# A change to a kernel

A Trainium2 kernel in raw Bass. Each change is traced through the code before it is run; then its result is given, and at the end why.

## The inputs

From the reference program:

~~~python
D_MODEL = 1024
BATCH = 1
SEQ = 128
DEPTH = 2
DEC_BATCH = 1
DEC_SEQ = 256
PAST_LEN = 128
GRID_W = 64
N_EVEN = (DEPTH + 1) // 2
N_ODD = DEPTH // 2
NA_HEADS = 8
NA_HD = 64
NA_W = NA_HEADS * NA_HD
NA_WIN_R = 8
NA_WIN_C = 16
FN_GROUPS = 4
FN_GW = 128
FN_W = FN_GROUPS * FN_GW
MIX0_IN = 3 * NA_W + FN_W
MIX0_OUT = NA_W + FN_W
HG_HEADS = 8
HG_DK = 128
HG_DV = 128
HG_KW = HG_HEADS * HG_DK
HG_VW = HG_HEADS * HG_DV
MIX1_IN = 3 * HG_KW + 2 * HG_VW
HG_CHUNK = 32
D_FF = 2816
N_SUB = 3
N_MOD = 3 * N_SUB
Q_BLOCK = 128
EPS = 1e-6
kernel_name = 'hybrid_natten_fnet_hgrn2_prefix_step'
_drawn_inputs = setup_inputs
def setup_inputs(seed: int = 0) -> dict:
    key = jax.random.key(seed)
    ks = jax.random.split(key, 20)
    nrm = lambda k, shape, s: jax.random.normal(k, shape, jnp.float32) * s
    return {
        'x_prompt': nrm(ks[0], (BATCH, SEQ, D_MODEL), 1.0),
        'x_sample': nrm(ks[1], (DEC_BATCH, DEC_SEQ, D_MODEL), 1.0),
        'cache_k': nrm(ks[2], (DEC_BATCH, N_EVEN, PAST_LEN, NA_HEADS, NA_HD), 1.0),
        'cache_v': nrm(ks[3], (DEC_BATCH, N_EVEN, PAST_LEN, NA_HEADS, NA_HD), 1.0),
        'state_hgrn': nrm(ks[4], (DEC_BATCH, N_ODD, 2, HG_HEADS, HG_DK, HG_DV), 0.5),
        'c': nrm(ks[5], (DEC_BATCH, D_MODEL), 1.0),
        'c_ctx': nrm(ks[6], (D_MODEL,), 1.0),
        'ada_w': nrm(ks[7], (DEPTH, D_MODEL, N_MOD * D_MODEL), 0.5 * D_MODEL ** -0.5),
        'ada_b': nrm(ks[8], (DEPTH, N_MOD * D_MODEL), 0.01),
        'norm_g': 1.0 + nrm(ks[9], (DEPTH, N_SUB, D_MODEL), 0.01),
        'ffn_w1': nrm(ks[10], (DEPTH, 2, D_MODEL, 2 * D_FF), D_MODEL ** -0.5),
        'ffn_w2': nrm(ks[11], (DEPTH, 2, D_FF, D_MODEL), D_FF ** -0.5),
        'mix0_w_in': nrm(ks[12], (N_EVEN, D_MODEL, MIX0_IN), D_MODEL ** -0.5),
        'mix0_w_out': nrm(ks[13], (N_EVEN, MIX0_OUT, D_MODEL), MIX0_OUT ** -0.5),
        'na_rpb': nrm(ks[14], (N_EVEN, NA_HEADS, 2 * NA_WIN_R - 1, 2 * NA_WIN_C - 1), 0.02),
        'mix1_w_in': nrm(ks[15], (N_ODD, D_MODEL, MIX1_IN), D_MODEL ** -0.5),
        'mix1_w_out': nrm(ks[16], (N_ODD, HG_VW, D_MODEL), HG_VW ** -0.5),
        'hg_lb_logits': nrm(ks[17], (DEPTH, 2, HG_KW), 1.0),
        'hg_norm_g': 1.0 + nrm(ks[18], (N_ODD, HG_DV), 0.01),
        'norm_f': 1.0 + nrm(ks[19], (D_MODEL,), 0.01),
    }
def setup_inputs(seed=0):
    import zlib
    import numpy as np
    out = dict(_drawn_inputs(seed))
    spreads = {}
    factors = {'cache_k': 3.006, 'norm_g': 5.409, 'na_rpb': 21.652, 'hg_norm_g': 54.905, 'norm_f': 31.187}
    for name, (base, spread) in spreads.items():
        noise = np.random.default_rng([zlib.crc32(name.encode()), seed]).standard_normal(out[name].shape)
        drawn = base * np.exp(spread * noise) if base else spread * noise
        out[name] = __import__('jax').numpy.asarray(drawn.astype(out[name].dtype))
    for name, factor in factors.items():
        out[name] = (out[name] * factor).astype(out[name].dtype)
    return out
~~~

## The kernel

This version passes the check below. Parts that the changes do not touch are left out, as marked.

~~~python
from contextlib import ExitStack
import numpy as np
import concourse.bass as bass
from concourse import mybir
F32 = mybir.dt.float32
F32R = mybir.dt.float32r
ALU = mybir.AluOpType
ACT = mybir.ActivationFunctionType
AX = mybir.AxisListType.X
P = 128
D = 1024
KT = D // P
# ... lines 13 to 18 stand in the diff
FT = DFF // P
HALF = FT // 2
NMOD = 9
GRID_W, ROWS = 64, 4
HEADS, HD = 8, 64
# ... lines 24 to 26 left out
SLOTS = 6
HG_HEADS = 8
# ... lines 29 to 41 left out
BW = P // COL_GROUPS
# ... lines 43 to 82 left out
STAGES = [("ffn", 0, 0), ("mix0", 0, 1), ("ffn", 0, 2), ("ffn", 1, 0), ("mix1", 1, 1), ("ffn", 1, 2)]
N_CHUNKS = {"ffn": FT + 2 * KT, "mix0": 12, "mix1": 24}
# ... lines 85 to 100 left out
BASE = [sum(N_CHUNKS[k] for k, _, _ in STAGES[:s]) for s in range(len(STAGES) + 1)]
def chunk_size(n):
    for s, (kind, _, _) in enumerate(STAGES):
        if BASE[s] <= n < BASE[s + 1]:
            return HALF * P if kind == "ffn" and n - BASE[s] >= FT else KT * 256
    return 0
def build(nc, x_prompt, x_sample, cache_k, cache_v, state_hgrn, c, c_ctx, ada_w, ada_b, norm_g,
# ... lines 108 to 110 left out
    n_stages = len(STAGES)
    total_chunks = BASE[n_stages]
    with ExitStack() as ctx:
        def sb(name, shape, dt=F32, stack=ctx):
            return stack.enter_context(nc.sbuf_tensor(name, shape, dt))
        def sem(name):
            return ctx.enter_context(nc.semaphore(name))
        ps = [ctx.enter_context(nc.psum_tensor(f"bank{i}", [P, 512], F32)) for i in range(8)]
        w_raw = [sb(f"w_raw{i}", [P, KT * 256]) for i in range(2)]
# ... lines 120 to 128 stand in the diff
        ada = [sb(f"ada{i}", [P, KT // 2, 256]) for i in range(2)]
        acc = sb("acc", [P, 2, 256])
        asum = sb("asum", [P, 4])
        cst = sb("cst", [P, C_KEEP])
        vrow = sb("vrow", [P, 2, P])
        vt = sb("vt", [P, 2 * P])
        cond = sb("cond", [P, KT, 32])
        prm = sb("prm", [P, DEPTH * NMOD * KT, 2])
        mod_a = sb("mod_a", [P, KT, 2])
        hgate = sb("hgate", [P, KT, 2])
        rr = sb("rr", [P, 2 * TB])
        warm = sb("warm", [P, 1])
        lb = sb("lb", [P, 6, 2 * HG_HEADS])
        same = sb("same", [P, IN_BLOCK, BW], mybir.dt.uint8)
        gg_base = nc.sbuf_base
        gg = sb("gg", [P, FT, 2, T], F32R)
# ... lines 145 to 147 left out
        silu_a = [sb(f"silu_a{i}", [P, T]) for i in range(2)]
        g_raw = [sb(f"g_raw{i}", [P, T]) for i in range(2)]
        rbs = sb("rbs", [P, T])
        sab = sb("sab", [P, 2, 2, 2])
# ... lines 152 to 159 left out
        vtok = at("vtok", [P, TB, NAW])
        fT = at("fT", [P, 4, T])
        bias = at("bias", [P, HEADS, SLOTS, GRID_W])
# ... lines 163 to 173 left out
        ab = xf[:, :, :].rearrange("p k t -> p (k t)").rearrange("p (b g c) -> p b g c", b=TB, g=4)
# ... lines 175 to 215 left out
        s_used = sem("w_used")
# ... lines 217 to 238 left out
        s_ms = sem("mean_ready")
        s_rs = sem("root_ready")
# ... lines 241 to 243 left out
        s_xs = sem("x_of_prompt_scaled")
        s_mod = sem("mod_ready")
        s_mh = sem("raw_hi_ready")
        s_ml = sem("raw_lo_ready")
# ... lines 248 to 253 stand in the diff
        s_sa = sem("silu_ready")
        s_gm = sem("g_ready")
        s_gh = sem("gh_ready")
        s_gl = sem("gl_ready")
# ... lines 258 to 312 left out
        RAW_ENTRY = {s: i for i, s in enumerate([s for s in range(1, n_stages) if STAGES[s][0] == "ffn"])}
# ... lines 314 to 347 left out
        def both_ways(t, h, at, lv):
            w = 1 << lv
            first = t[:, 0, h, at:at + BW]
# ... lines 351 to 369 left out
        def _(sp):
# ... lines 371 to 404 left out
            def load_mix0():
                sp.wait_ge(s_used, BASE[1])
# ... lines 407 to 409 left out
                for half in range(2):
                    for head in range(HEADS):
# ... lines 412 to 414 left out
                        sp.dma_start(bias[half * GRID_W:(half + 1) * GRID_W, head, :, :], src).then_inc(s_rpb, 16)
# ... lines 416 to 425 left out
            for s, (kind, layer, j) in enumerate(STAGES):
                n0 = BASE[s]
                if kind == "ffn":
                    w1, w2 = ffn_w1[layer, j // 2], ffn_w2[layer, j // 2]
                    first = 1 if s == 0 else 0
# ... lines 431 to 461 left out
        def _(pool):
# ... lines 463 to 475 left out
            def load_pairs(s):
                first, end = pair_at[s] + 1, min(pair_at[s] + n_pairs[s] + 1, n_all)
# ... lines 478 to 500 left out
            def block_products(pair):
# ... lines 502 to 506 left out
                for lv in range(LEVELS):
                    for d in range(2):
                        t = block_total(pair, d, lv).rearrange("p (n two) -> p n two", two=2)
                        ins = nc.gpsimd.tensor_tensor(block_total(pair, d, lv + 1), t[:, :, 0], t[:, :, 1], ALU.mult)
                    ins.then_inc(s_tot, 1)
                    pool.wait_ge(s_tot, LEVELS * pair + lv + 1)
            for s in range(2, n_stages):
                if STAGES[s][0] == "ffn":
# ... lines 515 to 524 left out
        def _(act):
            def split_hi(n, half_n, slot, size):
                act.wait_ge(s_raw[slot], 32 * half_n + 32)
                nc.scalar.activation(w_hi[slot][:, 0:size], w_raw[slot][:, 0:size], ACT.Copy).then_inc(s_hi, 1)
# ... lines 529 to 533 left out
            nc.scalar.activation(lb[:, 1:3, :], lb[:, 1:3, :], ACT.Exp).then_inc(s_lbe, 1)
            def squares(m, a, b):
                for k in range(a, b):
                    if m and k == KT - 1:
                        act.wait_ge(s_xg, m)
                        nc.scalar.activation(xf[:, k, 0:NP_], x[:, k, 0:NP_], ACT.Square)
                        act.wait_ge(s_x, 8 * m + k + 1)
                        nc.scalar.activation(xf[:, k, NP_:T], x[:, k, NP_:T], ACT.Square).then_inc(s_sq, 1)
# ... lines 542 to 548 stand in the diff
                    act.wait_ge(s_mod, m + 2)
                    nc.scalar.activation(xh[:, :, T:TX], prm[:, prm_tile(m, 0):prm_tile(m, 0) + KT, :], ACT.Copy)
                act.wait_ge(s_x, 8 * m + k + 1)
                for cnd, a, b in GROUPS:
                    last = nc.scalar.activation(xh[:, k, a:b], x[:, k, a:b], ACT.Copy, scale=mod_a[:, k, cnd:cnd + 1])
                last.then_inc(s_mh, 1)
            def raw_tiles(m, a, b):
                for k in range(a, b):
                    squares(m, k, k + 1)
                    if m in RAW_ENTRY:
                        raw_hi(m, k)
            def shifted(m, k):
                for cnd, a, b in GROUPS:
                    last = nc.scalar.activation(xh[:, k, a:b], xf[:, k, a:b], ACT.Identity,
# ... lines 563 to 575 stand in the diff
                if m in RAW_ENTRY:
                    raw_norm(m)
                    return
                if m == 0:
                    squares(0, 0, KT - 1)
                squares(m, KT - 1, KT)
                act.wait_ge(s_ms, m + 1)
                nc.scalar.activation(rr[:, :], ps[6][:, 0:2 * TB], ACT.Sqrt, bias=lb[:, 5, 0:1]).then_inc(s_rs, 1)
                if m == n_stages:
                    return
                if m:
                    act.wait_ge(s_used, BASE[m])
                    n = BASE[m] + 1
                    split_hi(n, n // 2, n % 2, chunk_size(n))
                for k in range(KT):
                    if m == 0 and k % 4 == 0:
                        if k:
                            split_hi(0, 0, 0, chunk_size(0))
                        act.wait_ge(s_ada, 4 + k)
                    for cnd, a, b in GROUPS:
# ... lines 596 to 599 left out
                        last = nc.scalar.activation(xh[:, k, a:b], xf[:, k, a:b], ACT.Identity,
                                                    bias=prm[:, prm_tile(m, 0) + k, cnd:cnd + 1])
                    last.then_inc(s_xh, 1)
                if m == 0:
                    split_hi(1, 0, 1, chunk_size(1))
            def ffn(s):
                n0, g0 = BASE[s], gh0[s]
                def w1_tile(cc, slot, cbase, size):
                    n = n0 + cc
                    act.wait_ge(s_used, n + 1)
                    nc.scalar.activation(silu_a[slot][:, :], ps[2 * slot][:, 0:T], ACT.Silu).then_inc(s_sa, 1)
                    split_hi(n + 2, n0 // 2 + cbase + 1, slot, size)
                    act.wait_ge(s_gm, g0 + cc + 1)
                    nc.scalar.activation(gg[:, bass.ds(cc, 1), 0, :].rearrange("p a t -> p (a t)"),
                                         g_raw[slot][:, :], ACT.Copy).then_inc(s_gh, 1)
                def entry():
# ... lines 616 to 621 stand in the diff
                        last.then_inc(s_sa, 1)
                    def next_weights(slot):
                        act.wait_ge(s_used, n0 + slot + 1)
                        split_hi(n0 + slot + 2, n0 // 2 + 1, slot, KT * 256)
                    def gated_hi(slot):
                        act.wait_ge(s_gm, g0 + slot + 1)
                        nc.scalar.activation(gg[:, slot, 0, :], g_raw[slot][:, :], ACT.Copy).then_inc(s_gh, 1)
                    def normed_hi(k):
                        act.wait_ge(s_xr, 8 * m + k + 1)
                        if k < KT - 1:
                            act.wait_ge(s_xrd, (KT - 1) * RAW_ENTRY[s] + k + 1)
                        else:
                            act.wait_ge(s_used, n0 + 2)
                        shifted(m, k)
                    next_weights(0)
                    raw_silu(0)
# ... lines 638 to 650 stand in the diff
                with act.Fori(1 if s in RAW_ENTRY else 0, FT // 2 - 1) as i:
                    for slot in range(2):
                        w1_tile(2 * i + slot, slot, i, KT * 256)
                for slot in range(2):
                    w1_tile(FT - 2 + slot, slot, FT // 2 - 1, HALF * P)
                def w2_next(d):
                    for half in range(2):
                        n = n0 + FT + 2 * d + half
                        act.wait_ge(s_used, n + 1)
                        split_hi(n + 2, (n0 + FT) // 2 + d + 1, half, HALF * P)
                if s + 1 in RAW_ENTRY:
                    for d in range(KT - 1):
                        w2_next(d)
                        if d:
                            raw_tiles(s + 1, d - 1, d)
                    raw_tiles(s + 1, KT - 2, KT - 1)
                    act.wait_ge(s_used, BASE[s + 1] - 1)
                    next_hi(BASE[s + 1] - 2)
# ... lines 669 to 671 left out
                if s == n_stages - 1:
                    for k in range(KT - 1):
                        squares(s + 1, k, k + 1)
                        nc.scalar.activation(z[:, k, :], x[:, k, :], ACT.Copy,
                                             scale=vt[:, V_NF + k:V_NF + k + 1]).then_inc(s_z, 1)
                    return
                squares(s + 1, 0, KT - 1)
                act.wait_ge(s_used, BASE[s + 1] - 1)
                next_hi(BASE[s + 1] - 2)
            def next_hi(n):
                if n + 1 not in BASE:
                    split_hi(n + 2, n // 2 + 1, n % 2, chunk_size(n + 2))
            def mix0(s):
                n0 = BASE[s]
                def copy_chunk(i):
                    act.wait_ge(s_used, n0 + i + 1)
                    b0, b1 = ps[2 * (i % 2)], ps[2 * (i % 2) + 1]
                    part, half = MIX0_ORDER[i]
                    if part == 2:
                        nc.scalar.activation(vtok[:, 0:2, half * 256:half * 256 + 256],
                                             b0[:, :].rearrange("p (b n) -> p b n", b=2), ACT.Copy)
                        last = nc.scalar.activation(vtok[:, 2, half * 256:half * 256 + 256], b1[:, 0:256], ACT.Copy)
# ... lines 694 to 699 left out
                    else:
                        dst = (None, kT, None, fT)[part]
                        nc.scalar.activation(dst[:, 2 * half, :], b0[:, 0:T], ACT.Copy)
                        last = nc.scalar.activation(dst[:, 2 * half + 1, :], b1[:, 0:T], ACT.Copy)
                    last.then_inc(s_pj, 1)
                def unit(t):
                    if 0 < t <= 24:
# ... lines 707 to 711 left out
                        nc.scalar.activation(probT[u % 2][:, 0:width], turned[:, 0:width], ACT.Copy).then_inc(s_pt, 1)
                    if t < 24:
# ... lines 714 to 717 left out
                        nc.scalar.activation(prob[t % 3][:, 0:width], scored[:, 0:width], ACT.Exp,
                                             bias=smax[:, t:t + 1], accum_out=ssum[:, t:t + 1]).then_inc(s_exp, 1)
                    if t >= 7 and t % 6 == 1:
                        pair = t // 6 - 1
                        act.wait_ge(s_pv, 6 * pair + 6)
                        nc.scalar.activation(gg[:, pair, 0, :], summed[:, 0:T], ACT.Copy).then_inc(s_ath, 1)
                def fourier_hi(g):
                    act.wait_ge(s_fo, 6 + g + 1)
                    nc.scalar.activation(gg[:, 4 + g, 0, :], ps[(6 + g) % 4][:, 0:T], ACT.Copy).then_inc(s_foh, 1)
# ... lines 727 to 740 left out
                fourier_hi(3)
                for t in range(21, 26):
                    unit(t)
                act.wait_ge(s_pj, pj0[s] + 8)
# ... lines 745 to 750 stand in the diff
                    raw_tiles(s + 1, 2 * i, 2 * i + 2)
                act.wait_ge(s_cache_out, 32)
                raw_tiles(s + 1, KT - 2, KT - 1)
            def mix1(s):
                n0 = BASE[s]
                def copy_chunk(i):
# ... lines 757 to 760 left out
                    act.wait_ge(s_used, n + 1)
                    if part == 4 and pair:
                        act.wait_ge(s_yg, 2 * pair)
                    if part == 3:
                        nc.scalar.activation(hv[b][:, 0:2, :], bank[0][:, :].rearrange("p (b n) -> p b n", b=2), ACT.Copy)
                        last = nc.scalar.activation(hv[b][:, 2, :], bank[1][:, 0:256], ACT.Copy)
                    else:
                        for h2 in range(2):
                            z = bank[h2][:, 0:T]
                            if part == 0:
                                last = nc.scalar.activation(hq[b][:, h2, :], z, ACT.Copy)
# ... lines 772 to 782 left out
                def decays(i):
                    pair, part = HG_ORDER[i]
                    b = pair % 2
                    if part in (1, 2):
                        d = part - 1
                        act.wait_ge(s_pj, pj0[s] + i + 1)
                        for h2 in range(2):
                            cc = d * HG_HEADS + 2 * pair + h2
                            f, k = hp_[b][:, d, h2, :], hk[b][:, d, h2, :]
                            nc.scalar.activation(f, f, ACT.Identity, bias=lb[:, 3, cc:cc + 1], scale=lb[:, 4, cc:cc + 1])
                            last = nc.scalar.activation(k, k, ACT.Copy, scale=lb[:, 4, cc:cc + 1])
# ... lines 794 to 808 left out
                def far_blocks(pair):
                    if pair:
                        act.wait_ge(s_ud, 2 * pair)
                    for h in range(2):
                        g = fill_no[pair, "far", h]
                        act.wait_ge(s_gb, g + 1)
                        nc.scalar.activation(amat[:, h, :], fill_bank(g)[:, 0:T], ACT.Copy).then_inc(s_ga, 1)
# ... lines 816 to 822 left out
                def turned(pair):
                    for h in range(2):
# ... lines 825 to 828 left out
                        nc.scalar.activation(ktok[h][:, :, :].rearrange("p a k -> p (a k)"), fill_bank(g)[:, :],
                                             ACT.Copy).then_inc(s_ga, 1)
                def summed(pair):
                    for h in range(2):
                        g = fill_no[pair, "values", h]
                        act.wait_ge(s_gb, g + 1)
                        nc.scalar.activation(sfin[h][:, :, :],
                                             fill_bank(g)[:, :].rearrange("p (d e v) -> p d e v", d=2, e=2)[:, :, 0, :],
                                             ACT.Copy).then_inc(s_ga, 1)
# ... lines 838 to 844 left out
                def rooted(pair):
                    for h in range(2):
                        g = fill_no[pair, "mean", h]
                        act.wait_ge(s_gb, g + 1)
                        nc.scalar.activation(orr[h][:, :], fill_bank(g)[:, 0:T], ACT.Sqrt,
                                             bias=lb[:, 5, 0:1]).then_inc(s_ga, 1)
                def y_hi(pair):
                    for h in range(2):
                        head = 2 * pair + h
                        act.wait_ge(s_yg, head + 1)
                        nc.scalar.activation(yh[:, head, :], yn[:, head, :], ACT.Copy).then_inc(s_oh, 1)
# ... lines 856 to 889 left out
                for slot in s_sfo:
                    act.wait_ge(slot, 32 * 4)
                for i in range(3):
                    act.wait_ge(s_used, n0 + 20 + i + 1)
# ... lines 894 to 899 stand in the diff
                {"ffn": ffn, "mix0": mix0, "mix1": mix1}[kind](s)
            norm(n_stages)
            act.wait_ge(s_ri, n_stages + 1)
            for f, (half, tb) in enumerate(PIECES):
                if f not in BY_VECTOR:
                    act.wait_ge(s_yT, half + 1)
                    nc.scalar.activation(y_piece(f), y_bank(f)[:, :], ACT.Copy,
                                         scale=rr[:, 2 * tb:2 * tb + 1]).then_inc(s_ya, 1)
        @block.vector
        def _(dve):
# ... lines 910 to 914 left out
            def split_lo(n, slot, size):
                dve.wait_ge(s_hi, n + 1)
                nc.vector.tensor_tensor(w_lo[slot][:, 0:size], w_raw[slot][:, 0:size],
                                        w_hi[slot][:, 0:size].bitcast(F32), ALU.subtract).then_inc(s_lo, 1)
# ... lines 919 to 922 left out
            def ada_half(p, half, s, first=False):
                at = p - PAIRS_FIRST - rows_before[s]
                if half == 0 and not first:
                    dve.wait_ge(s_adaT, at)
                dve.wait_ge(s_adaw[half], 16 * (p - PAIRS_FIRST) + 16)
                for k in range(KT // 2):
# ... lines 929 to 931 left out
                    for cnd in range(2):
                        scalar = cond[:, at_k, cnd:cnd + 1]
                        if at_k == 0:
                            ins = nc.vector.tensor_scalar(acc[:, cnd, :], ada[half][:, k, :], scalar, None, ALU.mult)
                        else:
                            ins = nc.vector.scalar_tensor_tensor(acc[:, cnd, :], ada[half][:, k, :], scalar,
                                                                 acc[:, cnd, :], ALU.mult, ALU.add)
# ... lines 939 to 967 left out
            nc.vector.tensor_tensor(lb[:, 2, :], lg[:, 1, :], lb[:, 0, :], ALU.subtract).then_inc(s_mod, 1)
# ... lines 969 to 987 left out
            def sum_squares(m, a=1, b=KT - 1):
                for k in range(a, b):
                    dve.wait_ge(s_sq, 8 * m + k + 1)
                    ins = nc.vector.tensor_tensor(xf[:, 0, :], xf[:, 0, :], xf[:, k, :], ALU.add)
                    if k < KT - 2:
                        link(ins)
                    else:
                        ins.then_inc(s_sqs, 1)
            def modulation(m, a, b):
                sc = prm_tile(m, 1)
                ng = vt[:, norm_col[m] + a:norm_col[m] + b].unsqueeze(2).broadcast_to([P, b - a, 2])
                return nc.vector.scalar_tensor_tensor(mod_a[:, a:b, :], prm[:, sc + a:sc + b, :], 1.0, ng,
                                                      ALU.add, ALU.mult)
# ... lines 1001 to 1004 left out
            def raw_lo(m, k):
                if k == 0:
                    dve.wait_ge(s_mh, 8 * RAW_ENTRY[m] + 1)
                    nc.vector.tensor_tensor(xl[:, :, T:TX], prm[:, prm_tile(m, 0):prm_tile(m, 0) + KT, :],
                                            xh[:, :, T:TX].bitcast(F32), ALU.subtract)
                dve.wait_ge(s_mh, 8 * RAW_ENTRY[m] + k + 1)
                for cnd, a, b in GROUPS:
                    last = nc.vector.scalar_tensor_tensor(xl[:, k, a:b], x[:, k, a:b], mod_a[:, k, cnd:cnd + 1],
                                                          xh[:, k, a:b].bitcast(F32), ALU.mult, ALU.subtract)
                last.then_inc(s_ml, 1)
            def raw_tiles(m, a, b):
                if m in RAW_ENTRY:
                    for k in range(a, b):
                        raw_lo(m, k)
            def scaled(m, k, root):
                for cnd, a, b in GROUPS:
                    last = nc.vector.scalar_tensor_tensor(xf[:, k, a:b], x[:, k, a:b], mod_a[:, k, cnd:cnd + 1],
                                                          root[:, a:b], ALU.mult, ALU.mult)
                    if k == 0 and a == 0:
                        last.then_inc(s_xs, 1)
                last.then_inc(s_xr, 1)
            def low(m, k):
                dve.wait_ge(s_xh, 8 * m + k + 1)
                for cnd, a, b in GROUPS:
                    last = nc.vector.scalar_tensor_tensor(xl[:, k, a:b], xf[:, k, a:b],
                                                          prm[:, prm_tile(m, 0) + k, cnd:cnd + 1],
# ... lines 1031 to 1041 stand in the diff
                    raw_norm(m)
                    return
                if m == n_stages:
                    dve.wait_ge(s_x, 8 * m + KT)
                    nc.vector.tensor_scalar(z[:, KT - 1, :], x[:, KT - 1, :], vt[:, V_NF + KT - 1:V_NF + KT], None,
                                            ALU.mult).then_inc(s_zv, 1)
                if m == 0:
                    first_copy(2)
                    sum_squares(0)
# ... lines 1051 to 1053 left out
                dve.wait_ge(s_rs, m + 1)
                if 0 < m < n_stages:
                    dve.wait_ge(s_mod, m + 2)
                nc.vector.reciprocal(rr[:, :], rr[:, :]).then_inc(s_ri, 1)
                if m == n_stages:
                    return
                if m == 0:
                    first_copy(0)
                    dve.wait_ge(s_rb, 1)
                    for k in range(4):
                        scaled(m, k, rb)
# ... lines 1065 to 1070 left out
                    for k in range(4, KT):
                        scaled(m, k, rb)
                    split_lo(0, 0, chunk_size(0))
                    first_copy(1)
                    for k in range(4):
                        low(m, k)
                    first_bias(1)
                    dve.wait_ge(s_ada, 8)
                    for k in range(4, KT):
                        low(m, k)
                    split_lo(1, 1, chunk_size(1))
# ... lines 1082 to 1088 left out
                for k in range(KT):
                    if k + 2 < KT:
                        scaled(m, k + 2, rb)
                    low(m, k)
                n = BASE[m] + 1
                split_lo(n, n % 2, chunk_size(n))
            def gates(s):
                dve.wait_ge(s_ada, norm_pairs[s] + 4)
                g = prm_tile(s, 2)
                link(nc.vector.tensor_scalar(hgate[:, :, :], prm[:, g:g + KT, :],
                                             0.5 if STAGES[s][0] == "ffn" else 1.0, None, ALU.mult))
            def residual(k, bank):
                for cnd, a, b in GROUPS:
                    last = nc.vector.scalar_tensor_tensor(
                        x[:, bass.ds(k, 1), a:b].rearrange("p a t -> p (a t)"), bank[:, a:b],
                        hgate[:, bass.ds(k, 1), cnd], x[:, bass.ds(k, 1), a:b].rearrange("p a t -> p (a t)"),
                        ALU.mult, ALU.add)
# ... lines 1106 to 1108 left out
            def ffn(s):
                n0, g0 = BASE[s], gh0[s]
                pa = pair_at[s]
                n_w1 = w1_pairs[s]
                late = int(s in RAW_ENTRY)
                def w1_tile(cc, slot, size, p, last=0):
                    n = n0 + cc
                    split_lo(n + 2, slot, size)
                    dve.wait_ge(s_sa, g0 + cc + 1)
                    nc.vector.tensor_tensor(g_raw[slot][:, :], silu_a[slot][:, :], ps[2 * slot + 1][:, 0:T],
                                            ALU.mult).then_inc(s_gm, 1)
# ... lines 1120 to 1127 left out
                    nc.vector.tensor_tensor(gg[:, bass.ds(cc, 1), 1, :].rearrange("p a t -> p (a t)"),
                                            g_raw[slot][:, :],
                                            gg[:, bass.ds(cc, 1), 0, :].rearrange("p a t -> p (a t)").bitcast(F32),
                                            ALU.subtract).then_inc(s_gl, 1)
                    if size != KT * 256:
                        ada_part()
                def entry():
                    def raw_scale(slot):
# ... lines 1136 to 1144 stand in the diff
                            last = nc.vector.scalar_tensor_tensor(g_raw[slot][:, a:b], g_raw[slot][:, a:b],
                                                                  sab[:, slot, 1, cnd:cnd + 1], silu_a[slot][:, a:b],
                                                                  ALU.add, ALU.mult)
                        last.then_inc(s_gm, 1)
                    def gated_lo(slot):
# ... lines 1150 to 1177 stand in the diff
                    entry()
                for slot in range(2):
                    w1_tile(2 * late + slot, slot, KT * 256, pa, None)
                with dve.Fori(1 + late, min(n_w1 + late, FT // 2 - 1)) as i:
                    for slot in range(2):
                        w1_tile(2 * i + slot, slot, KT * 256, pa + i - late, s)
                if n_w1 + late < FT // 2 - 1:
                    ada_sum(n_all - 1, s)
                    with dve.Fori(n_w1 + late, FT // 2 - 1) as i:
                        for slot in range(2):
                            w1_tile(2 * i + slot, slot, KT * 256, None)
                for slot in range(2):
                    w1_tile(FT - 2 + slot, slot, HALF * P, pa + n_w1 - 1 if n_w1 + late == FT // 2 else None, s)
                gates(s)
                if s + 1 in RAW_ENTRY:
                    scales(s + 1)
                def w2_tile(d, e, p):
                    n = n0 + FT + 2 * d
                    split_lo(n + 2, 0, HALF * P)
                    split_lo(n + 3, 1, HALF * P)
                    dve.wait_ge(s_used, n + 2)
# ... lines 1199 to 1205 left out
                if s + 1 in RAW_ENTRY:
                    for d in range(KT - 1):
                        w2_tile(d, d % 2, pa + n_w1 + d // 2 if looped and d < KT - 2 else None)
                        if d:
                            raw_tiles(s + 1, d - 1, d)
                        if d > 1:
                            sum_squares(s + 1, d - 1, d)
                    if looped:
                        ada_sum(pa + n_pairs[s] - 1, s)
                    raw_tiles(s + 1, KT - 2, KT - 1)
                    sum_squares(s + 1, KT - 2, KT - 1)
                    split_lo(BASE[s + 1], 0, chunk_size(BASE[s + 1]))
                    dve.wait_ge(s_used, BASE[s + 1])
# ... lines 1219 to 1227 left out
                sum_squares(s + 1)
                if chunk_size(BASE[s + 1]):
                    split_lo(BASE[s + 1], 0, chunk_size(BASE[s + 1]))
                dve.wait_ge(s_used, BASE[s + 1])
                residual(KT - 1, ps[5])
            def next_lo(n):
                if n + 1 not in BASE:
                    split_lo(n + 2, n % 2, chunk_size(n + 2))
            def last_residuals(s, n, bank, summed=1):
# ... lines 1237 to 1246 stand in the diff
                    if t < 24:
                        width = NP_ if units[t][2] == 0 else T
                        dve.wait_ge(s_sc, t + 1)
                        link(nc.vector.reduce_max(smax[:, t:t + 1], scored[:, 0:width], AX))
                        nc.vector.tensor_scalar(smax[:, t:t + 1], smax[:, t:t + 1], -1.0, None, ALU.mult).then_inc(s_mx, 1)
                        dve.wait_ge(s_exp, t + 1)
                        link(nc.vector.reciprocal(srec[:, t:t + 1], ssum[:, t:t + 1]))
                        nc.vector.tensor_scalar(prob[t % 3][:, 0:width], prob[t % 3][:, 0:width],
                                                srec[:, t:t + 1], None, ALU.mult).then_inc(s_pn, 1)
# ... lines 1256 to 1312 left out
                for i in range(3):
                    dve.wait_ge(s_used, n0 + 8 + i + 1)
                    for e in range(2):
                        residual(2 * i + e, ps[2 * (1 - i % 2) + e])
                    copy_rows(s, 11 + i)
# ... lines 1318 to 1324 stand in the diff
                    b = pair % 2
                    dve.wait_ge(s_dec, 2 * pair + 2)
                    if pair:
                        dve.wait_ge(s_ud, 2 * pair)
                    nc.vector.tensor_tensor(qq[:, 1, :, :], hq[b][:, :, :], hp_[b][:, 0, :, :], ALU.mult)
                    nc.vector.tensor_tensor(qq[:, 0, :, :], hq[b][:, :, :], hp_[b][:, 1, :, :], ALU.mult).then_inc(s_un, 1)
# ... lines 1331 to 1335 left out
                def grow_keys(pair, lv):
# ... lines 1337 to 1341 left out
                    for d in range(2):
                        k = halves(hk[pair % 2][:, d, :, :], lv)[:, :, d, :]
                        last = nc.vector.tensor_tensor(k, k, totals(pair, d, lv, 1 - d), ALU.mult)
                    last.then_inc(s_kg, 1)
                def grow_queries(pair, lv):
# ... lines 1347 to 1350 left out
                    for d in range(2):
                        q = halves(qq[:, 1 - d, :, :], lv)[:, :, 1 - d, :]
                        last = nc.vector.tensor_tensor(q, q, totals(pair, d, lv, d), ALU.mult)
                    last.then_inc(s_un, 1)
                def keep_diagonal(pair):
# ... lines 1356 to 1359 left out
                    nc.vector.tensor_tensor(near[:, :, :], near_part(fill_bank(g)),
                                            cst[:, C_ID32:C_ID32 + BW].unsqueeze(1).broadcast_to([P, 2 * TB, BW]),
                                            ALU.mult).then_inc(s_ge, 1)
                def keep_level(pair, lv):
# ... lines 1364 to 1366 left out
                    nc.vector.copy_predicated(near[:, :, :], same[:, lv, :].unsqueeze(1).broadcast_to([P, 2 * TB, BW]),
# ... lines 1368 to 1389 left out
                def gate_y(pair):
                    dve.wait_ge(s_pj, pj0[s] + HG_AT[pair, 4] + 1)
                    dve.wait_ge(s_yo, 2 * pair + 2)
                    for h in range(2):
                        y = yn[:, 2 * pair + h, :]
                        nc.vector.tensor_tensor(y, y, sg[:, h, :], ALU.mult).then_inc(s_yg, 1)
                def finish_last(h):
# ... lines 1397 to 1402 left out
                    nc.vector.tensor_tensor(yn[:, head, :], yn[:, head, :], sg[:, h, :], ALU.mult).then_inc(s_yg, 1)
# ... lines 1404 to 1457 left out
                for i in range(3):
                    next_lo(n0 + 20 + i)
                    dve.wait_ge(s_used, n0 + 20 + i + 1)
# ... lines 1461 to 1472 left out
            for f in BY_VECTOR:
                half, tb = PIECES[f]
                dve.wait_ge(s_yT, half + 1)
                nc.vector.tensor_scalar(y_piece(f), y_bank(f)[:, :], rr[:, 2 * tb:2 * tb + 1], None,
                                        ALU.mult).then_inc(s_yv, 1)
        @block.tensor
        def _(pe):
            def mm3(out, a, b, first, last):
                (ah, al), (bh, bl) = a, b
                nc.tensor.matmul(out, ah, bh, start=first, stop=False)
                nc.tensor.matmul(out, ah, bl, start=False, stop=False)
                return nc.tensor.matmul(out, al, bh, start=False, stop=last)
# ... lines 1485 to 1549 left out
            def mean_part(m, k):
# ... lines 1551 to 1554 left out
                for tb in range(TB):
# ... lines 1556 to 1558 left out
                if k:
                    last.then_inc(s_ms, 1)
            def y_turn(k):
# ... lines 1562 to 1568 left out
                for tb in range(TB):
# ... lines 1570 to 1573 left out
            def norm(m):
# ... lines 1575 to 1578 left out
                if 0 < m < n_stages and STAGES[m][0] != "ffn":
# ... lines 1580 to 1582 left out
            def spread(m):
                pe.wait_ge(s_ri, m + 1)
                for tb in range(TB):
                    last = nc.tensor.matmul(rb[:, tb * P:(tb + 1) * P], rr[:, 2 * tb:2 * tb + 1].broadcast_to([P, P]),
                                            ident, start=True, stop=True)
                last.then_inc(s_rb, 1)
# ... lines 1589 to 1599 stand in the diff
                    if STAGES[m - 1][0] != "ffn":
                        pe.wait_ge(s_x, 8 * m + 6 + 2 * slot)
                    pe.wait_ge(s_lo, BASE[m] + slot + 1)
                    for k in range(KT):
# ... lines 1604 to 1610 stand in the diff
                        elif k < KT - 1:
                            last.then_inc(s_xrd, 1)
                    last.then_inc(s_used, 1)
            def first_products(m, ws):
                n = BASE[m]
                outs = [ps[e][:, 0:T] for e in range(4)]
                def low(k):
                    pe.wait_ge(s_xl, 8 * m + k + 1)
                    for e in range(2):
                        last = nc.tensor.matmul(outs[e], ws[0][2 * k + e][0], xl[:, k, 0:T], start=False, stop=(k == KT - 1))
                    return last
                pe.wait_ge(s_lo, n + 1)
                for k in range(KT):
                    if m == 0 and k == 2:
                        first_turn(1)
                    if m == 0 and k == 4:
                        for kk in range(4):
                            low(kk)
                    pe.wait_ge(s_xh, 8 * m + k + 1)
                    for e in range(2):
                        for w in ws[0][2 * k + e]:
                            nc.tensor.matmul(outs[e], w, xh[:, k, 0:T], start=(k == 0 and w is ws[0][e][0]), stop=False)
                    if m:
                        if k == 0:
                            pe.wait_ge(s_hi, n + 2)
                        for e in range(2):
                            nc.tensor.matmul(outs[2 + e], ws[1][2 * k + e][0], xh[:, k, 0:T], start=(k == 0), stop=False)
                for k in range(4 if m == 0 else 0, KT):
                    last = low(k)
                last.then_inc(s_used, 1)
                pe.wait_ge(s_lo, n + 2)
                for k in range(KT):
                    for e in range(2):
                        if m == 0:
                            nc.tensor.matmul(outs[2 + e], ws[1][2 * k + e][0], xh[:, k, 0:T], start=(k == 0), stop=False)
                        nc.tensor.matmul(outs[2 + e], ws[1][2 * k + e][1], xh[:, k, 0:T], start=False, stop=False)
                        last = nc.tensor.matmul(outs[2 + e], ws[1][2 * k + e][0], xl[:, k, 0:T], start=False, stop=(k == KT - 1))
                last.then_inc(s_used, 1)
# ... lines 1649 to 1651 left out
            def features(m, n, slot, between=None):
                pe.wait_ge(s_lo, n + 1)
                outs = [ps[2 * slot + e][:, 0:T] for e in range(2)]
                ws = [wtile(slot, k, 256, e * P, (e + 1) * P) for k in range(KT) for e in range(2)]
# ... lines 1656 to 1660 left out
                last.then_inc(s_used, 1)
            def tokens(n, slot, between=None):
# ... lines 1663 to 1671 left out
                last.then_inc(s_used, 1)
            def last_products(s, n, parts, bank, between=None):
                pe.wait_ge(s_lo, n + 4)
                pe.wait_ge(s_x, 8 * (s + 1) + 4)
                for e in range(2):
# ... lines 1677 to 1680 left out
                    last.then_inc(s_used if e else s_half, 1)
            def out_products(i, parts, k0, k1, between=None):
# ... lines 1683 to 1689 left out
                if k1 == KT:
                    last.then_inc(s_used, 1)
            def ffn(s):
# ... lines 1693 to 1695 left out
                late = int(s in RAW_ENTRY)
# ... lines 1697 to 1699 left out
                def w1_tile(cc, slot, turn=None, entered=None):
# ... lines 1701 to 1703 left out
                    ws = w1_weights(slot)
# ... lines 1705 to 1711 left out
                    last.then_inc(s_used, 1)
# ... lines 1713 to 1727 left out
                def w2_tile(d, bank, guard, turn=None, between=None):
                    if guard:
                        pe.wait_ge(s_x, 8 * (s + 1) + d - 1)
                    for half in range(2):
# ... lines 1732 to 1740 left out
                        last.then_inc(s_used, 1)
# ... lines 1742 to 1759 left out
            def mix0(s):
# ... lines 1761 to 1838 left out
                def out_step(i, k, first=False, last=False):
# ... lines 1840 to 1842 left out
                    if last:
                        ins.then_inc(s_used, 1)
# ... lines 1845 to 2106 left out
~~~

## The check

Each version is built for the chip and then run in the instruction-level simulator with its race detector on. The run must end, and the outputs must be finite and agree with the reference within bounds. A version can fail by a data race, a semaphore race, a deadlock, NaN or inf, wrong values, a read of memory that it has not written, or a refusal by the build. The simulator fills memory that was never written with NaN and refuses most reads of bytes that still belong to an earlier tile. The race detector takes semaphore waits and drains, with what follows from them, as order. Queue order serves between TensorE's matmuls and transposes, except in the row-tile case below; on another engine it does not order a compute instruction's write after an earlier compute instruction's read, whatever the distance. It also counts as data races, when nothing orders them, two engines on one PSUM bank and 32-partition quadrant, reads included; two matmuls from different row tiles of one tiling mode into one bank and quadrant; and two Pool instructions in which different Q7 cores both read or both write the same 16 partitions, the cores being counted from each operand's start partition. A wait on an engine's compute instruction covers its earlier compute instructions. Most reads of SBUF or PSUM bytes last written under another tensor's name are refused, padding included.

## Change 1, to the kernel above

~~~diff
--- before.py
+++ after.py
@@ -13,6 +13,7 @@
 NP_, NS_ = 128, 256
 T = NP_ + NS_
 TX = T + 2
+XP = T + 16
 TB = T // P
 DEPTH = 2
 DFF = 2816
@@ -120,9 +121,9 @@
         w_hi = [sb(f"w_hi{i}", [P, KT * 256], F32R) for i in range(2)]
         w_lo = [sb(f"w_lo{i}", [P, KT * 256], F32R) for i in range(2)]
         x = sb("x", [P, KT, T])
-        xh = sb("xh", [P, KT, TX], F32R)
+        xh = sb("xh", [P, KT, XP], F32R)
         xl_base = nc.sbuf_base
-        xl = sb("xl", [P, KT, TX], F32R)
+        xl = sb("xl", [P, KT, XP], F32R)
         xin = nc.alloc_sbuf_tensor_at("xin", [P, TB, D], F32, offset=xl_base)
         z = nc.alloc_sbuf_tensor_at("z", [P, KT, T], F32, offset=xl_base)
         xf = sb("xf", [P, KT, T])
@@ -248,6 +249,7 @@
         s_xrd = sem("raw_read")
         s_rbs = sem("root_copied")
         s_ar = sem("raw_products_scaled")
+        s_sab = sem("shift_products_copied")
         s_xr = sem("x_scaled")
         s_xh = sem("xh_ready")
         s_xl = sem("xl_ready")
@@ -542,7 +544,7 @@
                         continue
                     act.wait_ge(s_x, 8 * m + k + 1)
                     nc.scalar.activation(xf[:, k, :], x[:, k, :], ACT.Square).then_inc(s_sq, 1)
-                    if k == KT - 2:
+                    if k == KT - 2 and not (m in RAW_ENTRY and STAGES[m - 1][0] != "ffn"):
                         nc.scalar.activation(warm[:, 0:1], lb[:, 5, 0:1], ACT.Sqrt)
             def raw_hi(m, k):
                 if k == 0:
@@ -563,13 +565,13 @@
                                                 bias=prm[:, prm_tile(m, 0) + k, cnd:cnd + 1])
                 last.then_inc(s_xh, 1)
             def raw_norm(m):
-                squares(m, KT - 1, KT)
-                raw_hi(m, KT - 1)
-                act.wait_ge(s_ms, m + 1)
-                nc.scalar.activation(rr[:, :], ps[6][:, 0:2 * TB], ACT.Sqrt, bias=lb[:, 5, 0:1]).then_inc(s_rs, 1)
                 act.wait_ge(s_used, BASE[m])
                 n = BASE[m] + 1
                 split_hi(n, n // 2, n % 2, chunk_size(n))
+                squares(m, KT - 1, KT)
+                act.wait_ge(s_ms, m + 1)
+                nc.scalar.activation(rr[:, :], ps[6][:, 0:2 * TB], ACT.Sqrt, bias=lb[:, 5, 0:1]).then_inc(s_rs, 1)
+                raw_hi(m, KT - 1)
                 act.wait_ge(s_rb, m + 1)
                 nc.scalar.activation(rbs[:, :], rb[:, 0:T], ACT.Copy).then_inc(s_rbs, 1)
             def norm(m):
@@ -616,6 +618,9 @@
                     m, first = s, 2 * RAW_ENTRY[s]
                     def raw_silu(slot):
                         act.wait_ge(s_ar, first + slot + 1)
+                        for e in range(2):
+                            nc.scalar.activation(sab[:, slot, e, :], ps[2 * slot + e][:, T:TX], ACT.Copy).then_inc(s_sab, 1)
+                        act.wait_ge(s_sab, 2 * (first + slot) + 2)
                         for cnd, a, b in GROUPS:
                             last = nc.scalar.activation(silu_a[slot][:, a:b], silu_a[slot][:, a:b], ACT.Silu,
                                                         bias=sab[:, slot, 0, cnd:cnd + 1])
@@ -638,13 +643,10 @@
                     for k in range(3):
                         normed_hi(k)
                     gated_hi(0)
-                    normed_hi(3)
-                    normed_hi(4)
+                    for k in range(3, KT):
+                        normed_hi(k)
                     next_weights(1)
-                    normed_hi(5)
                     raw_silu(1)
-                    normed_hi(6)
-                    normed_hi(7)
                     gated_hi(1)
                 if s in RAW_ENTRY:
                     entry()
@@ -745,6 +747,7 @@
                 act.dma_start(new_v[0, 0].rearrange("t h d -> t (h d)"), vtok[:, 0, :]).then_inc(s_cache_out, 16)
                 act.wait_ge(s_nk, 1)
                 act.dma_start(new_k[0, 0].rearrange("t h d -> t (h d)"), nk[:, :]).then_inc(s_cache_out, 16)
+                nc.scalar.activation(warm[:, 0:1], lb[:, 5, 0:1], ACT.Sqrt)
                 for i in range(3):
                     act.wait_ge(s_used, n0 + 8 + i + 1)
                     next_hi(n0 + 8 + i)
@@ -894,6 +897,7 @@
                     next_hi(n0 + 20 + i)
                     if i == 1:
                         raw_tiles(s + 1, 0, 4)
+                nc.scalar.activation(warm[:, 0:1], lb[:, 5, 0:1], ACT.Sqrt)
                 raw_tiles(s + 1, 4, KT - 1)
             for s, (kind, _, _) in enumerate(STAGES):
                 norm(s)
@@ -1031,11 +1035,11 @@
                                                           xh[:, k, a:b].bitcast(F32), ALU.add, ALU.subtract)
                 last.then_inc(s_xl, 1)
             def raw_norm(m):
-                raw_lo(m, KT - 1)
+                n = BASE[m] + 1
+                split_lo(n, n % 2, chunk_size(n))
                 dve.wait_ge(s_rs, m + 1)
                 nc.vector.reciprocal(rr[:, :], rr[:, :]).then_inc(s_ri, 1)
-                n = BASE[m] + 1
-                split_lo(n, n % 2, chunk_size(n))
+                raw_lo(m, KT - 1)
                 dve.wait_ge(s_rbs, RAW_ENTRY[m] + 1)
             def norm(m):
                 if m in RAW_ENTRY:
@@ -1136,9 +1140,7 @@
                         dve.wait_ge(s_used, n0 + slot + 1)
                         a, b = ps[2 * slot], ps[2 * slot + 1]
                         nc.vector.tensor_tensor(silu_a[slot][:, :], a[:, 0:T], rbs[:, :], ALU.mult)
-                        nc.vector.tensor_copy(sab[:, slot, 0, :], a[:, T:TX])
-                        nc.vector.tensor_tensor(g_raw[slot][:, :], b[:, 0:T], rbs[:, :], ALU.mult)
-                        nc.vector.tensor_copy(sab[:, slot, 1, :], b[:, T:TX]).then_inc(s_ar, 1)
+                        nc.vector.tensor_tensor(g_raw[slot][:, :], b[:, 0:T], rbs[:, :], ALU.mult).then_inc(s_ar, 1)
                     def raw_gate(slot):
                         dve.wait_ge(s_sa, g0 + slot + 1)
                         for cnd, a, b in GROUPS:
@@ -1150,28 +1152,25 @@
                         dve.wait_ge(s_gh, g0 + slot + 1)
                         nc.vector.tensor_tensor(gg[:, slot, 1, :], g_raw[slot][:, :], gg[:, slot, 0, :].bitcast(F32),
                                                 ALU.subtract).then_inc(s_gl, 1)
-                    scaled(s, 0, rbs)
-                    scaled(s, 1, rbs)
+                    for k in range(3):
+                        scaled(s, k, rbs)
                     raw_scale(0)
+                    scaled(s, 3, rbs)
+                    scaled(s, 4, rbs)
                     split_lo(n0 + 2, 0, KT * 256)
-                    scaled(s, 2, rbs)
-                    scaled(s, 3, rbs)
                     raw_gate(0)
                     low(s, 0)
+                    scaled(s, 5, rbs)
                     low(s, 1)
-                    scaled(s, 4, rbs)
                     low(s, 2)
-                    scaled(s, 5, rbs)
+                    scaled(s, 6, rbs)
+                    low(s, 3)
                     gated_lo(0)
-                    low(s, 3)
-                    scaled(s, 6, rbs)
-                    low(s, 4)
                     scaled(s, 7, rbs)
-                    low(s, 5)
+                    for k in range(4, KT):
+                        low(s, k)
                     raw_scale(1)
                     split_lo(n0 + 3, 1, KT * 256)
-                    low(s, 6)
-                    low(s, 7)
                     raw_gate(1)
                     gated_lo(1)
                 if late:
@@ -1237,10 +1236,10 @@
                 sum_squares(s + 1, summed, KT - 2)
                 dve.wait_ge(s_half, mixer_no[s] + 1)
                 residual(KT - 2, ps[bank])
-                raw_tiles(s + 1, KT - 2, KT - 1)
                 sum_squares(s + 1, KT - 2, KT - 1)
                 dve.wait_ge(s_used, n + 4)
                 residual(KT - 1, ps[bank + 1])
+                raw_tiles(s + 1, KT - 2, KT - 1)
             def mix0(s):
                 n0 = BASE[s]
                 def unit(t):
@@ -1318,7 +1317,8 @@
                     next_lo(n0 + 8 + i)
                     add_rows(s, 11 + i)
                     raw_tiles(s + 1, 2 * i, 2 * i + 2)
-                last_residuals(s, n0 + 8, 4)
+                    sum_squares(s + 1, max(1, 2 * i), 2 * i + 2)
+                last_residuals(s, n0 + 8, 4, 6)
             def mix1(s):
                 n0 = BASE[s]
                 def start_pair(pair):
@@ -1589,11 +1589,12 @@
             def raw_products(m, ws):
                 first = 8 * RAW_ENTRY[m]
                 def of_norm(k):
-                    if k == 1:
+                    late = STAGES[m - 1][0] != "ffn"
+                    if k == (3 if late else 1):
                         mean_part(m, 0)
-                    if k == 2:
+                    if k == (4 if late else 2):
                         mean_part(m, KT - 1)
-                    if k == 5:
+                    if k == (6 if late else 4):
                         spread(m)
                 pe.wait_ge(s_ada, pair_at[m])
                 for slot in range(2):
@@ -1604,7 +1605,7 @@
                         if slot == 0:
                             pe.wait_ge(s_ml, first + k + 1)
                         for e in range(2):
-                            last = mm3(ps[2 * slot + e][:, 0:TX], ws[slot][2 * k + e], (xh[:, k, :], xl[:, k, :]),
+                            last = mm3(ps[2 * slot + e][:, 0:TX], ws[slot][2 * k + e], (xh[:, k, 0:TX], xl[:, k, 0:TX]),
                                        k == 0, k == KT - 1)
                         if slot == 0:
                             of_norm(k)
~~~

### Trace

1. The hunks in order.
- `XP = T + 16` = 400. `xh` and `xl` become `[P, 8, 400]` (they were 386 wide).
- `s_sab` is a new semaphore.
- `squares` drops its warm Sqrt for entries that follow a mixer.
- ACT `raw_norm`: `split_hi` moves first and `raw_hi(m, 7)` moves after the root.
- `raw_silu`: ACT now copies columns T:TX of `ps[2*slot+e]` to `sab`.
- ACT entry: `normed_hi(3..7)` all come before `next_weights(1)` and `raw_silu(1)`.
- `mix0` and `mix1` each gain one warm Sqrt.
- DVE `raw_norm`: `split_lo` first, `raw_lo(7)` after the reciprocal.
- DVE `raw_scale` loses both `sab` copies, and the DVE entry is reordered.
- `last_residuals`: `raw_tiles(6,7)` follows the last residual.
- `mix0` DVE: `sum_squares` is spread over the loop, with `summed` = 6.
- PE `of_norm`: trips 3, 4, 6 after a mixer, else 1, 2, 4. The product operands become `0:TX`.

2. Padding. A row of `xl` is 8·400·4 = 12800 bytes. `xin` (3·1024·4) and `z` (8·384·4) take 12288 each from `xl_base`, so both still fit inside. Is padding read under a foreign name? The products read `xh[:, k, 0:TX]` and `xl[:, k, 0:TX]`. Columns T:TX are written by `raw_hi` and `raw_lo` at k == 0, the others per tile. Columns 386 to 399 are read by no printed line. Growth is 896 bytes per partition; the full total cannot be formed.

3. Raw entries are stages 2, 3 and 5, numbered 0, 1 and 2; 2 and 5 follow mixers.
For m = 2, PE slot 0 runs trips 0 to 3, then `mean_part(2, 0)`, trip 4, `mean_part(2, 7)`, trips 5 and 6, `spread`, trip 7.
Can trip 7 be what the mean needs? Tile 7's square comes from `squares(m, KT - 1, KT)`, which stands before the `s_ms` wait and depends on residual 7, itself waiting only for `s_used` n+4. The mean therefore completes after trip 4 without `raw_hi(7)`. The root raises `s_rs`, DVE raises `s_ri`, and `spread` proceeds. ACT does `raw_hi(7)` after the root, DVE `raw_lo(7)` after the reciprocal, so trip 7 gets its `s_ml`. No cycle.
For m = 3, with means after trips 1 and 2 and spread after 4, the same dependencies hold.

4. Is the moved weight split early? `act.wait_ge(s_used, BASE[m])` still precedes `split_hi(n, ...)`, so the matmuls that last read that slot are done. DVE `split_lo` waits `s_hi` n+1, which follows from that same wait. DVE has already passed residual 7, so nothing ACT needs is held back.

5. Spread sums in `mix0`: i = 0 sums tile 1, i = 1 tiles 2 and 3, i = 2 tiles 4 and 5. `last_residuals` then runs an empty range 6..6 and later tile 6, which raises `s_sqs` once, as before. Each sum waits `s_sq` 8m+k+1. ACT makes squares 2i and 2i+1 in the same trip from residuals DVE has already issued; DVE's preceding `raw_tiles` waited on later ACT work for those tiles. No sum lost or doubled.

6. `raw_tiles(6,7)` after residual 7: PE trip 6 waits longer, and residual 7 needs only `s_used` n+4 from products already issued. The order of `s_ml` stays 7 then 8.

7. Are the new ACT reads safe against DVE on the same bank? `raw_scale(slot)` reads `ps[2*slot]`, then `ps[2*slot+1]` with `.then_inc(s_ar, 1)`; the wait on the second covers the first. ACT copies begin after `act.wait_ge(s_ar, first + slot + 1)`. DVE then goes to `scaled` or `split_lo`, both in SBUF. The copies read PSUM, written by the slot's products, into a `[P, 2]` fp32 SBUF slice, which the Trainium skill's PSUM page allows ScalarE.

8. Counts of `s_sab`: two per call. Entry 0 slot 0 waits 2, slot 1 waits 4; entry 1 slot 0 has first = 2 and waits 6; entry 2 slot 1 has first = 4 and waits 2·5+2 = 12. Each equals all increments so far, so the bias operand is complete. DVE reads `sab[:, slot, 1, ...]` after `s_sa`, raised by a later ACT instruction. The next entry's overwrite is behind that DVE read, through the `s_gm` wait in `gated_hi`.

9. Are the banks freed too early? Formerly `s_ar` marked the last PSUM read; now ACT reads after it. Slot 0 is next written by tile cc = 2, whose operands are the normed tiles: `normed_hi(0)` follows `raw_silu(0)` on ACT, so its `s_xh` covers the copies.
Slot 1 is different: `raw_silu(1)` now follows every `normed_hi`, and `split_lo(n0 + 3, ...)` depends on `next_weights(1)`, also before it. Neither xh/xl readiness nor `s_lo` orders PE's cc = 3 write after the copies. What would is a wait on `s_gm` g0+2, since `raw_gate(1)` waits `s_sa`.
PE's wait lines in `w1_tile` are left out. In the steady tiles DVE reads `ps[2 * slot + 1]` only at its `s_gm` instruction, after `split_lo(n + 2, ...)`, so slot reuse there needs something at least as late as `s_gm`. Whether cc = 3 uses that same wait is not printed, so this stays a residual risk.

10. Entry order by hand. DVE: scaled 0..2, raw_scale(0), scaled 3 and 4, split_lo, raw_gate(0). ACT: next_weights(0), raw_silu(0), normed 0..2, gated_hi(0), normed 3..7.
`low(0)` needs normed 0, available. `low(3)` needs gated_hi(0), whose `s_gm` came from raw_gate(0), and scaled 3. `low(7)` needs normed 7: scaled 7 precedes it, and `s_used` n0+2 comes from PE slot 1, which needs no later entry work. Then raw_scale(1), next_weights(1), raw_silu(1), raw_gate(1), gated_hi(1), gated_lo(1) meet without a cycle. PE's reads of xh/xl tile k end before overwrite, by `s_xrd` 7·entry+k+1, passed on to DVE through `s_xh`.

11. `xf` reuse: scaled 0..2 overwrite squares after `s_rs` and `s_rbs`, which follow `s_ms`, hence both mean reads. `spread` waits `s_ri`, so `rr` is ready; `rbs` is copied after `s_rb`.

12. Warm Sqrt: writes `warm`, reads the eps in `lb[:, 5, 0:1]` used elsewhere. It only warms the table; the old site is suppressed for exactly m = 2 and 5. No printed line reads `warm`.

13. Every printed dependency closes. The riskiest new access is ACT's read of `ps[2]` and `ps[3]` after `s_ar` in slot 1; `raw_gate`'s wait on `s_sa` before raising `s_gm` closes it if PE's reuse is keyed to `s_gm`, as the steady pipeline requires. Failing that, a data race would come first. The forecast is a pass.

Verdict before the run: it passes the check (chance of passing: 80 in 100).

### Result

The version passed the check. It also gave the right result on a Trainium2 chip.

## Why change 1 passed

A near version failed with a data race:

~~~text
PsumBankConflict: PSUM bank conflict (core 0): Activation READ(bank0) and the earlier DVE READ(bank0) both use PSUM bank 0, partitions 0-31, and nothing orders them: the earlier instruction is DVE instruction #667 and engine Activation is only synchronized with DVE instructions through #660.
Prior Instruction I-3388 : DVE TensorTensor wait:S[w_used]>=51 out=[dt.float32@silu_a0_set:[[384, 128], [1, 384]]] in=[dt.float32@bank0_set:[[512, 128], [1, 384]], dt.float32@rbs_set:[[384, 128], [1, 384]]] op=AluOpType.mult 
[cut]
~~~

From that version to this one:

~~~diff
--- before.py
+++ after.py
@@ -618,9 +618,8 @@
                     m, first = s, 2 * RAW_ENTRY[s]
                     def raw_silu(slot):
-                        act.wait_ge(s_used, n0 + slot + 1)
+                        act.wait_ge(s_ar, first + slot + 1)
                         for e in range(2):
                             nc.scalar.activation(sab[:, slot, e, :], ps[2 * slot + e][:, T:TX], ACT.Copy).then_inc(s_sab, 1)
                         act.wait_ge(s_sab, 2 * (first + slot) + 2)
-                        act.wait_ge(s_ar, first + slot + 1)
                         for cnd, a, b in GROUPS:
                             last = nc.scalar.activation(silu_a[slot][:, a:b], silu_a[slot][:, a:b], ACT.Silu,
~~~

The easiest place to break is the new ACT copy of `ps[2 * slot + e][:, T:TX]` into `sab`. Once PE finishes a slot, DVE in `raw_scale` reads columns 0:T of the same two banks. The columns are disjoint, but the checker counts by bank and quadrant, reads included. The Trainium skill's PSUM page likewise says two engines reading one bank and quadrant at once collide.

The line that holds is `act.wait_ge(s_ar, first + slot + 1)`, placed before the copies. `s_ar` is raised by DVE's second multiply, over `b[:, 0:T]`, and a wait on an engine's compute instruction covers its earlier compute instructions, so the read of `ps[2 * slot]` is covered too.

The near version waited there on `s_used, n0 + slot + 1`, which orders ACT after PE only, and waited on `s_ar` after the copies. Its message names a DVE TensorTensor with `S[w_used]>=51`, reading bank0 and `rbs` into `silu_a0`. With 38 chunks for stage 0 and 12 for stage 1, n0 is 50 at stage 2, so this is `raw_scale(0)` there. The ACT instruction is not printed; it is likely the copy from `ps[0][:, T:TX]`. The near version on a chip: not run. The present version gave the right result on a chip.

The trace in hindsight. The forecast was right. Step 7 decided it: `s_ar` covers both DVE reads, and DVE then works in SBUF; step 8's counts 2, 4, 6 and 12 recount correctly.

Step 10 is false for one tile: "xh/xl tile k end before overwrite, by `s_xrd` 7·entry+k+1". `s_xrd` is raised only for `k < KT - 1`, and for tile 7 ACT waits `s_used` n0+2.

Step 9's doubt over tile cc = 3 rests on left-out waits in PE's `w1_tile`. The checker's pass shows that this write is ordered after the copies, though not by which line; "as the steady pipeline requires" in step 13 is a guess. Step 3 also leans on partly unprinted `mean_part`.

To carry over. When a PSUM read moves from one engine to another, check that something orders it with the other engine's reads of that bank and quadrant (here the new reader waits on the last one), not only with the matmul that filled it, even where the columns differ.
